# A change to a kernel

A Trainium2 kernel in raw Bass. Each change is traced through the code before it is run; then its result is given, and at the end why.

## The inputs

From the reference program:

~~~python
D_MODEL = 1024
BATCH = 1
SEQ = 256
DEPTH = 2
HEAD_DIM = 64
MIX_WIDTH = D_MODEL
N_HEADS_A = (MIX_WIDTH // 2) // (2 * HEAD_DIM)
DV_A = 2 * HEAD_DIM
N_HEADS_B = (MIX_WIDTH // 2) // HEAD_DIM
DILATED_PATTERNS = ((128, 1), (512, 4), (2048, 16))
N_HEADS_C = (MIX_WIDTH // 2) // HEAD_DIM
MOBA_BLOCK = 256
MOBA_TOPK = 3
MOBA_Q_CHUNK = 16
N_HEADS_D = (MIX_WIDTH // 2) // HEAD_DIM
FORGET_BIAS_INIT = 4.0
Q_BLOCK = 128
NUM_BUCKETS = 32
MAX_DISTANCE = 128
N_BIAS_HEADS = max(N_HEADS_A + N_HEADS_B, N_HEADS_C)
D_FF = -(-8 * D_MODEL // (3 * 256)) * 256
LN_EPS = 1e-5
DEEPNORM_ALPHA = (2 * DEPTH) ** 0.25
DEEPNORM_BETA = (8 * DEPTH) ** -0.25
ATTN_SCALE = HEAD_DIM ** -0.5
AB_SIZES = [N_HEADS_A * 2 * HEAD_DIM, N_HEADS_A * 2 * HEAD_DIM, N_HEADS_A * DV_A,
            N_HEADS_B * HEAD_DIM, N_HEADS_B * HEAD_DIM, N_HEADS_B * HEAD_DIM]
CD_SIZES = [N_HEADS_C * HEAD_DIM] * 3 + [N_HEADS_D * HEAD_DIM] * 3 + [N_HEADS_D]
IN_AB = sum(AB_SIZES)
NA_KH = 8
def setup_inputs(seed=0):
    out = dict(first_inputs(seed))
    for name, value in second_inputs(seed + 1).items():
        if name != "x":
            out[name + "_2"] = value
    return out
def setup_inputs(seed=0):
    import zlib
    import numpy as np
    out = dict(_drawn_inputs(seed))
    spreads = {}
    factors = {'b_ada': 3.955,
     'diff_subln_g': 8.0,
     'forget_b': 32.056,
     'b_ada_2': 2.797,
     'norm_g_2': 8.0,
     'qk_norm_g_2': 8.0,
     'na_rpb_2': 8.0,
     'wa_sink_2': 8.0}
    for name, (base, spread) in spreads.items():
        noise = np.random.default_rng([zlib.crc32(name.encode()), seed]).standard_normal(out[name].shape)
        drawn = base * np.exp(spread * noise) if base else spread * noise
        out[name] = jnp.asarray(drawn.astype(out[name].dtype))
    for name, factor in factors.items():
        out[name] = (out[name] * factor).astype(out[name].dtype)
    return out
~~~

## The kernel

This version passes the check below. Parts that the changes do not touch are left out, as marked.

~~~python
from contextlib import ExitStack
import numpy as np
import concourse.bass as bass
from concourse import mybir
F32 = mybir.dt.float32
F32R = mybir.dt.float32r
ALU = mybir.AluOpType
ACT = mybir.ActivationFunctionType
AX = mybir.AxisListType
P = 128
D = 1024
NT = D // P
T = 256
# ... lines 14 to 17 left out
CW = 256
# ... lines 19 to 90 left out
        at = self.total
        self.total += n
        return at
class At:
    def __init__(self, reg, u, unroll, n):
        self.reg, self.u, self.unroll, self.n = reg, u, unroll, n
    def __call__(self, f):
        first = f(self.u)
        if self.reg is None:
            return first
        steps = [f(self.u + self.unroll * k) for k in range(self.n)]
        by = steps[1] - steps[0]
        assert all(b - a == by for a, b in zip(steps, steps[1:])), steps
        return self.reg * by + first if by else first
def each(eng, lo, hi, unroll, body, chain=None, links=0):
    for s in range(lo, hi):
        body(At(None, s, 1, 1))
class Chain:
    def __init__(self, eng, sem):
        self.eng, self.sem, self.k, self.reg, self.per = eng, sem, 0, None, 0
    def enter(self, reg, per):
        self.reg, self.per, self.start = reg, per, self.k
    def leave(self, n):
        assert self.k - self.start == self.per, (self.k - self.start, self.per)
        self.k, self.reg = self.start + n * self.per, None
    def mark(self, ins):
        self.k += 1
        ins.then_inc(self.sem, 1)
        return self.k
    def wait(self, k):
        self.eng.wait_ge(self.sem, self.reg * self.per + k if self.reg is not None else k)
    def link(self, ins):
        self.wait(self.mark(ins))
class Chunk:
# ... lines 125 to 131 stand in the diff
class Stage:
    def __init__(self, kind, *, ada=None, bias=None, bias_in=None, chunks=None, diff=None,
                 first=None, gain=None, gain_b=None, gate=None, groups=None, h_wait=None, half=None, hidden=None,
                 hi=None, host=None, items=None, koff=None, ktile=None, last_ln=None, layer=None, hosted=None,
                 mm=None, n=None, name=None, nblk=None, need=None, normed=None, o_wait=None, out=None, pairs=None,
                 q_in=None, qoff=None, qtile=None, ready=None, rmm=None, ro=None, root=None, rows=None, sums=None, scale=None,
                 shift=None, silu=None, sink=None, sq=None, steps=None, take=None, unroll=None, vblk=None,
                 vcol=None, vrow=None, vw=None, what=None, x=None, x_out=None, a32=None, halves=None, sub=None):
        self.kind, self.ada, self.bias, self.bias_in = kind, ada, bias, bias_in
        self.chunks, self.diff, self.first, self.gain, self.gain_b = chunks, diff, first, gain, gain_b
        self.gate, self.groups, self.h_wait, self.half, self.hidden = gate, groups, h_wait, half, hidden
        self.hi, self.host, self.items, self.koff, self.ktile = hi, host, items, koff, ktile
        self.last_ln, self.layer, self.hosted, self.mm, self.n = last_ln, layer, hosted, mm, n
        self.name, self.nblk, self.need, self.normed, self.o_wait, self.out = name, nblk, need, normed, o_wait, out
        self.pairs, self.q_in, self.qoff, self.qtile, self.ready = pairs, q_in, qoff, qtile, ready
        self.rmm, self.ro, self.root, self.rows, self.sums, self.scale = rmm, ro, root, rows, sums, scale
        self.shift, self.silu, self.sink, self.sq, self.steps = shift, silu, sink, sq, steps
        self.take, self.unroll, self.vblk, self.vcol, self.vrow = take, unroll, vblk, vcol, vrow
        self.vw, self.what, self.x, self.x_out, self.a32 = vw, what, x, x_out, a32
        self.halves, self.sub = halves, sub
class Group:
    def __init__(self, n, tally, done):
        self.n, self.tally, self.done = n, tally, done
class Item:
    def __init__(self, what, chunk, grp, host, n):
        self.what, self.chunk, self.grp, self.host, self.n = what, chunk, grp, host, n
class Rows:
    def __init__(self, chunks, host, grp):
        self.chunks, self.host, self.grp = chunks, host, grp
# ... lines 161 to 174 left out
def _build(nc, ctx, a, c, out):
# ... lines 176 to 200 left out
    ACC = sb("ada_partial", [P, 2, 2, AW])
# ... lines 202 to 312 left out
    CHUNKS, PIECES, GROUPS, ADA = [], [], [], []
    W = {"ada": [a["w_ada"][0], a["w_ada"][1], a["w_ada_2"][0], a["w_ada_2"][1]]}
# ... lines 315 to 317 left out
    def chunk(kind, w, k0, kt, c0, cw=CW, order=None):
        ch = Chunk(len(CHUNKS), kind, w, k0, kt, c0, cw, order)
        CHUNKS.append(ch)
        if kind == "g":
            for k in range(0, kt, PIECE):
                pc = Piece(len(PIECES), ch, k, min(PIECE, kt - k))
                PIECES.append(pc)
                ch.pieces.append(pc)
# ... lines 326 to 337 left out
        m, at = ch.order
        return 1 if m < 2 or (m == 3 and at * AW >= 5 * D) else 2
    def ada_chunk():
        m, k = ada_at["m"], ada_at["c"]
        ch = chunk("a", view(W["ada"][m]), AK * (k % AG), AK, AW * (k // AG), AW, order=(m, k // AG))
        ADA.append(ch)
        ada_at["c"] += 1
        if ada_at["c"] == ADA_CHUNKS[m]:
            ada_at.update(m=m + 1, c=0)
        return ch
    PLAN = []
# ... lines 349 to 366 left out
        kind = it.what[0]
        return [12] if kind == "kv" else [(0 if kind == "q" else 8) + it.what[1] + j for j in range(2)] \
            if kind in "qk" else []
    def add(kind, **k):
        now = dict(h_wait=h_ready.total, o_wait=o_done.total, x=x_ready.total,
                   bias_in=bias_in.total, last_ln=False)
        PLAN.append(Stage(kind, **{**now, **k}))
        return PLAN[-1]
    def ada_run(n):
        add("ada", chunks=[ada_chunk() for _ in range(n)], hosted=len(ADA))
    def need(ada, last):
        n = sum(ADA_CHUNKS[:ada]) + D // CW * (last + 1)
        assert n <= len(ADA), (n, len(ADA))
        return n // AG
    def mod(kind, ada, shift, scale, n, gain=None, gain_b=None, last_ln=False):
        s = add(kind, ada=ada, shift=shift, scale=scale, n=n, gain=gain, gain_b=gain_b, last_ln=last_ln,
                need=None if last_ln else need(ada, max(shift, scale)))
# ... lines 384 to 386 left out
            s.rstd = rstd_sq.take(1)
            if kind == "rms":
                s.quarters, s.spread, s.copied = rstd_in.take(1), rstd_mm.take(4), rstd_cp.take(2)
            if kind == "ln":
                s.mean, s.cen = mean_mm.take(1), centred.take(8)
        if kind == "ln":
            s.x_out = x_ready.take(1)
        if not last_ln:
            s.src = mod_src.take(8) if kind != "mod" else None
            s.hi, s.h = mod_hi.take(8), h_ready.take(8)
            s.xn = x_norm.take(8) if kind == "ln" else None
    def ffn(w_in, w_out, n, ada, gate, half, hosted, first):
        steps, host = [], hosted
        for s in range(NF // 2):
            g = chunk("g", view(w_in), 0, KC, CW * s)
            a1 = ada_chunk() if host and len(ADA) < sum(ADA_CHUNKS) else None
            u = chunk("g", view(w_in), 0, KC, DFF + CW * s)
            steps.append(Step(g=g, u=u, host=a1, gg=group("act"), ug=group("dve")))
        done = len(ADA) if steps[-1].host is None and host else None
        add("ffn_in", hosted=done, n=n, steps=steps, silu=silu_g.take(11), a32=act32.take(11), hi=act_hi.take(11),
            ready=act_ready.take(11), host=host)
        groups = []
        for m in range(4):
            cs = [chunk("g", view(w_out), k, min(KC, NF - k), CW * m) for k in range(0, NF, KC)]
            groups.append(Rows(chunks=cs, host=ada_chunk() if steps[-1].host and m < 3 else None,
                               grp=group("dve")))
        add("proj", n=n, groups=groups, ada=ada, gate=gate, half=half, hidden=True, first=first,
# ... lines 414 to 421 stand in the diff
            need=need(ada, gate))
    def qkv(w, items, n, hosted, q_n, layer):
        st = add("qkv", n=n, items=[], ready=h_ready.total, first=n == T, layer=layer)
        for c0, what in items:
            if what[0] == "forget":
                st.items.append(Item(what=what, chunk=None, grp=None, host=None, n=n))
            else:
                ch = chunk("g", view(w), 0, KC, c0)
                host = ada_chunk() if len(st.items) < hosted else None
                st.items.append(Item(what=what, chunk=ch, grp=group("act"), host=host,
                                     n=q_n if what[0] == "q" else n))
        st.done = ev_act.total
        if layer >= 2:
            st.sq, st.sums, st.root, st.rstd = qn_sq.take(13), qn_sums.take(13), qn_root.take(4), qn_rstd.take(4)
            st.rows = {t: q_n if t < 8 else n for t in range(13)}
            st.mm, st.take = {}, {}
            for at in sorted(QK_AT):
                for what in QK_AT[at]:
                    if what[0] in ("spread", "rope", "dup"):
                        st.mm[what], st.take[what] = qn_mm.take(1), qn_read.take(1)
            st.bias_in = bias_in.total + 16 * 34
        st.hosted = len(ADA)
        state.update(q_in=st.done, normed=None, hosted=st.hosted)
    def heads(qtile, ktile, vcol, out, bias, sink=None, diff=False, nblk=lambda qt: 4, qoff=0, koff=0, vblk=0,
              vrow=640, vw=P):
        return [Half(n=0, p=p, qt=qt, nb=nblk(qt), q=qtile(p), k=ktile(p), qoff=qoff, koff=koff, vblk=vblk,
# ... lines 448 to 455 stand in the diff
            h.u, h.ex = scores.take(2), exp_done.take(2)
            h.mx, h.sc = nmax.take(2), scaled.take(1)
            h.sk = sink_done.take(2) if h.sink is not None else None
            h.pb = probs.take(h.units)
            h.second = second.take(1) if h.diff else None
            h.pv = pv_done.take(1)
            h.o = o_done.take(1) if h.qt else o_done.total
        for n, h in enumerate(halves):
            h.tu, h.cp = turned.take(h.slots), copied.take(h.slots)
            if sub and n == sub[1]:
                s.sub_cp = copied.take(2)
        at = 0
        for h in halves:
            h.pt = at
            at += h.slots
    def causal_heads(q, k, vcol, out_tile, bias, diff=False):
        return heads(lambda p: q + p, lambda p: k + p, lambda p: vcol + P * p, lambda p: out_tile + p, bias,
                     diff=diff, nblk=lambda qt: qt + 1, vrow=D)
    def t5(h0):
        def bias(p, hh, qt):
            at = T * h0(p, hh) + (P if qt == 0 else 0)
            return BT[:, at:at + P * (qt + 1)]
        return bias
    add("setup")
    ada_run(8)
    mod("mod", 0, 0, 1, T)
# ... lines 482 to 491 stand in the diff
    mod("ln", 1, 0, 1, T, gain=8, gain_b=40)
    qkv(a["w_in_cd"][0],
        [(0, ("q", 0)), (256, ("q", 2)), (3072, ("forget",)), (512, ("k", 0)), (768, ("k", 2)), (1024, ("v", 0)),
         (1280, ("v", 256)), (1536, ("q", 4)), (1792, ("q", 6)), (2048, ("k", 4)), (2304, ("k", 6)),
         (2560, ("v", 512)), (2816, ("v", 768))], T, 10, T, 1)
    add("bias", what="t5", rows=(12, 8), take=bias_in.take(16 * 9))
    attention(causal_heads(0, 0, 0, 0, t5(lambda p, hh: 2 * p + hh))
              + causal_heads(4, 4, 512, 4, lambda p, hh, qt: CAUSAL[:, T - P * (qt + 1):T]))
    FORGET = PLAN[-1].halves[8:]
    w_out(a["w_o"][1], T, 1, 2, True, 3)
    mod("ln", 1, 3, 4, T, gain=16, gain_b=48)
    ffn(a["w_ffn_in"][1], a["w_ffn_out"][1], T, 1, 5, False, True, True)
    mod("ln", 1, 0, 0, T, gain=24, gain_b=56, last_ln=True)
    for l in range(DEPTH):
        last = l == DEPTH - 1
        n = 2 * T
        mod("rms", 2 + l, 0, 1, n, gain=64 + 24 * l)
        ffn(a["w_ffn_up_2"][l, 0], a["w_ffn_down_2"][l, 0], n, 2 + l, 2, True, True, False)
        mod("rms", 2 + l, 3, 4, n, gain=64 + 24 * l + 8)
        qkv(a["w_in_2"][l],
            [(1024, ("k", 0)), (2048, ("kv",)), (1280, ("k", 2)), (512, ("q", 4)), (768, ("q", 6)), (0, ("q", 0)),
             (256, ("q", 2)), (1536, ("v", 0)), (1792, ("v", 256))], n, 2 if last else 5, T if last else n, 2 + l)
        add("bias", what="na", layer=l, take=bias_in.take(16 * 34))
        state["normed"] = qn_read.total
        halves = heads(lambda p: p, lambda p: p, lambda p: P * p, lambda p: p,
                       lambda p, hh, qt: BT[:, 512 * (2 * p + hh) + T * qt:512 * (2 * p + hh) + T * qt + T])
        halves += heads(lambda p: 4 + p, lambda p: 5 + p // 2, lambda p: 512 + HD * (p // 2), lambda p: 4 + p,
                        lambda p, hh, qt: WINDOW[:, qt, :], sink=lambda p: 8 * l + 2 * p, vw=HD)
        if not last:
            one = dict(nblk=lambda qt: 2, qoff=T, koff=T, vblk=2, bias=None)
            halves += heads(lambda p: p, lambda p: p, lambda p: P * p, lambda p: p, **one)
            halves += heads(lambda p: 4 + p, lambda p: 5 + p // 2, lambda p: 512 + HD * (p // 2), lambda p: 4 + p,
                            sink=lambda p: 8 * l + 2 * p, vw=HD, **one)
        attention(halves)
# ... lines 526 to 530 left out
    assert len(ADA) == sum(ADA_CHUNKS), len(ADA)
# ... lines 532 to 553 left out
    def wait_slot(eng, at, f):
        if f(at.u).n < RAW:
            return
        before = lambda s: CHUNKS[f(s).n - RAW]
        if before(at.u).kind == "g":
            wait_split(eng, at, lambda s: before(s).pieces[-2])
            if at.reg is not None:
                eng.sem_inc(sp_waited, 1)
            wait_split(eng, at, lambda s: before(s).pieces[-1])
# ... lines 563 to 574 left out
    def _(sp):
# ... lines 576 to 592 left out
        def bias(s, part, parts):
            if part == 0:
                sp.wait_ge(skew_out, 48)
                sp.wait_ge(region_free, 1)
                sp.wait_ge(h_ready.sem, s.h_wait)
                if s.what == "na":
                    sp.wait_ge(na_out, 16)
            if s.what == "t5":
                h0, n = s.rows
                tiles = [(CAUSAL[:, :], c["neg_causal"])]
                for r in range(0, P, T5_COPIES):
                    src = bass.AP(t5_dram.tensor, h0 * BIAS_L + P - 1 - r,
                                  [[N_T5 * BIAS_L - 1, T5_COPIES], [BIAS_L, n], [1, T]])
                    tiles.append((BT[r:r + T5_COPIES, 0:n * T].rearrange("p (h k) -> p h k", h=n), src))
            else:
                tiles, row = [], NA_ROWS * NA_WIDTH
                for q in range(4):
                    half, qt = q % 2, q // 2
                    for h in range(NA_H):
                        src = bass.AP(na_dram.tensor, (s.layer * NA_H + h) * row + (3 - q) * NA_WIDTH + 63,
                                      [[NA_LINE - 1, 64], [NA_WIDTH, 4], [1, 64]])
                        dst = BT[64 * half:64 * half + 64, 512 * h + T * qt:512 * h + T * qt + T]
                        tiles.append((dst.rearrange("p (i k) -> p i k", i=4), src))
                if part == 0:
                    for dst, src in ((SPREAD, c["head_spread"]), (COS[:, :], c["cos"]), (SIN[:, :], c["sin"]),
                                     (dup[0][:, :], c["dup0"]), (dup[1][:, :], c["dup1"])):
                        sp.dma_start(dst, src).then_inc(spread_in, 16)
                tiles += [(NEIGH[:, :], c["neg_neighbour"]), (WINDOW[:, :, :].rearrange("p q k -> p (q k)"), c["neg_window"])]
# ... lines 621 to 627 stand in the diff
                for it in s.items:
                    if it.chunk:
                        load_one(it.chunk)
                    parts = 7 if s.layer < 2 else 5
                    if 2 <= s.items.index(it) < 2 + parts:
                        bias(after, s.items.index(it) - 2, parts)
                    if it.host:
                        load_one(it.host)
            elif s.kind == "ffn_in":
                ffn_in(s)
            elif s.kind == "proj":
                for g in s.groups:
                    for ch in g.chunks:
                        load_one(ch)
                    if g.host:
                        load_one(g.host)
        sp.wait_ge(out_cp, 4)
        sp.dma_start(out.rearrange("a (q p) d -> p (a q) d", p=P), OUTR[:, :, :]).then_inc(out_dma, 16)
        sp.wait_ge(out_dma, 16)
    @block.gpsimd
    def _(pool):
        chain = Chain(pool, pool_chain)
        def const(dst, src):
            pool.dma_start(dst, src).then_inc(const_in, 16)
        def setup():
            for t in credited:
                pool.sem_inc(t.sem, t.credit)
# ... lines 655 to 685 left out
        for s in PLAN:
# ... lines 687 to 696 left out
            elif s.kind == "attn":
                if s.sub:
# ... lines 699 to 707 left out
    def _(pe):
        closed, one = {"at": 0}, At(None, 0, 1, 1)
# ... lines 710 to 715 left out
        def ada(at, f):
            close(f(at.u).raw_order)
        def close(a):
            while closed["at"] < a // AG:
                sum_rows(closed["at"])
                closed["at"] += 1
        def sum_rows(g):
            nv = vectors(ADA[AG * g])
# ... lines 724 to 726 left out
            for v in range(nv):
                part = ACC[:, g % 2, v, :].rearrange("p (j q i) -> p j q i", q=4, i=32)
                for q in range(4):
                    o = B_ADA[32 * q:32 * q + 32, P * v:P * v + P].rearrange("p (j i) -> p j i", i=32)
                    ins = mm(o, ones[:, 0:32], part[:, :, q, :], True, True)
# ... lines 732 to 737 left out
        def features(at, f, grp, kt_all, k_base, xh, xl, n, width=2, left=None, ready=None, hook=None):
            ch = f(at.u)
            for i, pc in enumerate(ch.pieces):
                wait_split(pe, at, lambda s: f(s).pieces[i])
# ... lines 742 to 756 left out
        def tokens(ch, grp, n, col, cw, bank_of, at_col):
            def part(wh, wl, k, kk):
                for tt in range(n // P):
                    o = bank_of(tt)[:, at_col(tt):at_col(tt) + cw]
                    first = kk == 0 and at_col(tt) == 0
                    h, lo = HH[:, kk, tt * P:(tt + 1) * P], HL[:, kk, tt * P:(tt + 1) * P]
                    mm(o, h, wh[:, k, col:col + cw], first, False)
# ... lines 764 to 766 left out
            return part
# ... lines 768 to 796 left out
        def qkv(s):
            for i, it in enumerate(s.items):
# ... lines 799 to 808 left out
                wait_bank(one, lambda _: grp)
                pair = PAIR[grp.n % 2]
                if it.what[0] == "v":
                    part = tokens(ch, grp, s.n, 0, CW, lambda tt: pair[tt // 2], lambda tt: CW * (tt % 2))
                    features(one, lambda _: ch, grp, KC, 0, HH, HL, s.n, 0, part, hook=hook)
                elif it.what[0] == "kv":
                    part = tokens(ch, grp, s.n, P, P, lambda tt: pair[1], lambda tt: P * tt)
                    features(one, lambda _: ch, grp, KC, 0, HH, HL, s.n, 1, part, ready=ready, hook=hook)
                else:
                    features(one, lambda _: ch, grp, KC, 0, HH, HL, it.n, ready=ready, hook=hook)
                if it.host:
                    ada(one, lambda _: it.host)
            if s.hosted:
                close(s.hosted)
        def ffn_in(s):
            def step(at, ready=None):
                wait_bank(at, lambda k: s.steps[k].gg)
                features(at, lambda k: s.steps[k].g, s.steps[at.u].gg, KC, 0, HH, HL, s.n, ready=ready)
                if s.steps[at.u].host:
                    ada(at, lambda k: s.steps[k].host)
                wait_bank(at, lambda k: s.steps[k].ug)
                features(at, lambda k: s.steps[k].u, s.steps[at.u].ug, KC, 0, HH, HL, s.n)
            step(At(None, 0, 1, 1), modulated(s.h_wait))
            each(pe, 1, 11, unroll(s), step)
            if s.hosted:
                close(s.hosted)
        def proj(s, norm):
# ... lines 836 to 841 stand in the diff
            def two(at):
                for b in range(2):
                    grp = lambda k: s.groups[2 * k + b]
                    wait_bank(at, lambda k: grp(k).grp)
                    for j in range(len(grp(0).chunks)):
                        features(at, lambda k: grp(k).chunks[j], grp(at.u).grp, kt, KC * j, xh, xl, s.n,
                                 ready=hidden if s.hidden and at.u == 0 and b == 0 else None)
                    if grp(at.u).host:
                        ada(at, lambda k: grp(k).host)
                    if b or at.u:
                        sums(norm, 2 * at.u + b - 1, s.groups[2 * at.u + b - 1].grp.done)
            for k in range(2):
                two(At(None, k, 1, 1))
            if s.hosted:
                close(s.hosted)
        def setup():
            pe.wait_ge(cond_in, 16 * 4)
            pe.transpose(B_ADA[:, 0:24], ROWS[0][0:24, :], ident[0:24, 0:24]).then_inc(setup_mm, 1)
            pe.wait_ge(rows_in, 16 * 10)
            at = 0
            for r in ROWS:
                n = r.shape[0]
                ins = pe.transpose(BANK[0][:, at:at + n], r[:, :], ident[0:n, 0:n])
                at += n
            ins.then_inc(setup_mm, 1)
            pe.wait_ge(const_in, 16 * 9)
            mm(BANK[2][0:N_T5, 0:BIAS_L], TABLE[:, :], ONEHOT[:, :], True, True).then_inc(setup_mm, 1)
# ... lines 869 to 909 left out
        def busy(n):
            for _ in range(n):
# ... lines 912 to 930 left out
        def attn(s):
            def busy(h, n):
                after_sub = s.sub and h.n in (s.sub[1] + 1, s.sub[1] + 2)
                for _ in range(n if h.nb < 4 and h.vrow == D and not after_sub else 0):
# ... lines 935 to 994 left out
            hs = s.halves
            score(hs[0])
            score(hs[1])
            for i, h in enumerate(hs):
# ... lines 999 to 1004 left out
                if s.sub and i == s.sub[1]:
# ... lines 1006 to 1014 left out
        for before, s, after in zip([None] + PLAN, PLAN, PLAN[1:] + [None]):
            if s.kind == "setup":
                setup()
            elif s.kind == "ada":
                for ch in s.chunks:
                    ada(one, lambda _, ch=ch: ch)
                    if ch is s.chunks[6]:
                        turn_tokens()
                close(s.hosted)
# ... lines 1024 to 1031 left out
            elif s.kind == "attn":
                attn(s)
# ... lines 1034 to 1036 left out
    def _(act):
        chain = Chain(act, act_chain)
        late = list(range(SPLIT))
        one = At(None, 0, 1, 1)
# ... lines 1041 to 1047 left out
        def flush():
            while late:
                g = late.pop(0)
                split(one, lambda _: PIECES[g])
# ... lines 1052 to 1115 left out
        def modulate(s):
            act.wait_ge(ada_out, s.need)
            ad = AD[s.ada]
# ... lines 1119 to 1155 left out
        def qkv(s):
            if s.layer == 0:
                act.wait_ge(skew_out, 48)
            for i, it in enumerate(s.items):
# ... lines 1160 to 1162 left out
                for j, p in enumerate(it.chunk.pieces):
                    ahead(one, lambda _: p, split, late)
                    if s.layer >= 2:
                        qk_roots(s, i, j)
                used(one, lambda _: it.chunk.pieces[-1])
                pair, kind, n = PAIR[it.grp.n % 2], it.what[0], it.n
                if kind in "qk":
                    dst, t = (QB if kind == "q" else KB), it.what[1]
                    for j in range(2):
                        ins = act.activation(dst[:, t + j, 0:n], pair[j][:, 0:n], ACT.Copy,
                                             scale=-SCALE if s.first and kind == "q" else 1.0)
                elif kind == "v":
                    row = D if s.first else 640
# ... lines 1176 to 1187 left out
        def ffn_in(s):
# ... lines 1189 to 1193 left out
            def step(at):
                gg = s.steps[at.u].gg
                for i in range(KC // PIECE):
                    ahead(at, lambda k: s.steps[k].g.pieces[i], split, late)
                used(at, lambda k: s.steps[k].g.pieces[-1])
# ... lines 1199 to 1203 left out
                for i in range(KC // PIECE):
                    ahead(at, lambda k: s.steps[k].u.pieces[i], split, late)
# ... lines 1206 to 1208 left out
        def proj(s, norm):
            for m, g in enumerate(s.groups):
                for ch in g.chunks:
                    for p in ch.pieces:
                        ahead(one, lambda _: p, split, late)
                    if m and ch is g.chunks[0]:
                        squares(norm, m - 1, s.groups[m - 1].grp.done)
# ... lines 1216 to 1221 left out
        def attn(s):
            hs = s.halves
            def exp(h):
                first = 2 * (h.n % 2)
# ... lines 1226 to 1231 left out
                for hh in range(2) if h.sink is not None else ():
                    act.activation(ES[:, first + hh:first + hh + 1], SINK[:, h.sink + hh:h.sink + hh + 1], ACT.Exp,
                                   bias=NM[:, first + hh:first + hh + 1]).then_inc(sink_done.sem, 1)
                for hh in range(2):
                    j, nk = first + hh, P * h.nb
# ... lines 1237 to 1242 left out
                    slot = h.pt + k
                    act.wait_ge(turned.sem, h.tu + k + 1)
                    if slot >= 4:
                        reader = [g for g in hs if g.pt <= slot - 4 < g.pt + g.slots][0]
                        act.wait_ge(pv_done.sem, reader.pv + 1)
                    bank = B_T[(h.cp + k) % 2]
                    act.activation(PT[:, slot % 4, 0:nb, :], bank[:, 0:P * nb].rearrange("p (b n) -> p b n", n=P),
                                   ACT.Copy).then_inc(copied.sem, 1)
            def sub_squares():
                for j in range(2):
                    act.wait_ge(o_done.sem, hs[4 * j + 3].o + 1)
                    act.activation(T1[:, j, :].rearrange("p (t n) -> p t n", t=2), OF[:, 2 * j:2 * j + 2, :], ACT.Square
                                   ).then_inc(sub_sq, 1)
            def sub_roots():
                for j in range(2):
                    act.wait_ge(sub_mm, j + 1)
                    ins = act.activation(T2[:, j, :], B_T[(s.sub_cp + j) % 2][:, :], ACT.Sqrt, bias=EPS[:, 0:1],
                                         scale=1.0 / P)
                    ins.then_inc(copied.sem, 1)
                act.wait_ge(copied.sem, s.sub_cp + 2)
                act.sem_inc(sub_rt, 1)
            exp(hs[0])
            for i, h in enumerate(hs):
                if i + 1 < len(hs):
                    exp(hs[i + 1])
                copy(h)
                if s.sub and i == s.sub[0]:
# ... lines 1270 to 1275 stand in the diff
            elif s.kind == "ada":
                flush()
            elif s.kind in ("mod", "ln", "rms"):
                if s.kind != "mod":
                    stats(s, before)
                if not s.last_ln:
                    modulate(s)
                else:
                    context()
                if s.kind == "mod":
                    lambdas()
            elif s.kind == "qkv":
                qkv(s)
            elif s.kind == "ffn_in":
                ffn_in(s)
            elif s.kind == "proj":
                proj(s, after)
            elif s.kind == "attn":
                attn(s)
            elif s.kind == "finish":
                for b in (0, 2):
                    act.wait_ge(out_mm, b + 1)
                    act.activation(OUTR[:, b // 2, 0:512], BANK[b][:, :], ACT.Copy).then_inc(out_cp, 1)
    @block.vector
    def _(dve):
        chain = Chain(dve, dve_chain)
        late = list(range(SPLIT))
        closed = {"read": 0, "acc": [0, 0]}
        one = At(None, 0, 1, 1)
        def split(at, f):
            split_low(dve, at, f)
        def flush():
            while late:
                g = late.pop(0)
# ... lines 1310 to 1320 stand in the diff
                    dve.wait_ge(ada_sum, g - 1)
            w, nv = raw_ap(ch.n, AK, AW), vectors(ch)
            for k in range(AK * part // parts, AK * (part + 1) // parts):
                for v in range(nv):
                    acc = ACC[:, g % 2, v, :]
                    i = first + k if ch.order[0] < 2 else 8 + 2 * (first + k) + v
                    if first + k == 0:
                        ins = dve.tensor_scalar(acc, w[:, k, :], SILU_C[:, i:i + 1], None, ALU.mult)
                    else:
                        chain.wait(closed["acc"][v])
                        ins = dve.scalar_tensor_tensor(out=acc, in0=w[:, k, :], scalar=SILU_C[:, i:i + 1], in1=acc,
                                                       op0=ALU.mult, op1=ALU.add)
                    closed["acc"][v] = chain.mark(ins)
            if part == parts - 1:
                chain.wait(closed["acc"][nv - 1])
                dve.sem_inc(ada_used, 1)
        def ahead_of(at, f, host=None, hook=None):
            n = len(f(at.u).pieces)
            for i in range(n):
                ahead(at, lambda k: f(k).pieces[i], split, late)
                if host:
                    ada(at, host, i, n)
                if hook:
                    hook(i)
        def close(a):
            while closed["read"] < a // AG:
                columns(closed["read"])
                closed["read"] += 1
        def columns(g):
            m, at = ADA[AG * g].order
            nv, n = vectors(ADA[AG * g]), AW // P
# ... lines 1352 to 1403 left out
        def norm(s):
            n, ad = s.n, AD[s.ada]
# ... lines 1406 to 1477 left out
                    ins = dve.tensor_tensor(HL[:, t, 0:n], full, HH[:, t, 0:n].bitcast(F32), ALU.subtract)
                ins.then_inc(h_ready.sem, 1)
            for t in range(NT + 1):
                if t < NT:
                    scaled_tile(t)
                if t and not s.last_ln:
                    low_tile(t - 1)
            if s.kind == "ln" and not s.last_ln:
                dve.wait_ge(x_norm.sem, s.xn + NT)
            if s.kind == "ln":
                dve.drain().then_inc(x_ready.sem, 1)
        def ffn_in(s):
            n = s.n
            def step(at):
                ahead_of(at, lambda k: s.steps[k].g, (lambda k: s.steps[k].host) if s.steps[at.u].host else None)
                ahead_of(at, lambda k: s.steps[k].u)
                used(at, lambda k: s.steps[k].u.pieces[-1])
                dve.wait_ge(silu_g.sem, at(lambda k: s.silu + k + 1))
                dve.wait_ge(act_ready.sem, at(lambda k: s.ready + k))
                pair = PAIR[s.steps[at.u].ug.n % 2]
                for j in range(2):
                    ins = dve.tensor_tensor(T2[:, j, 0:n], T1[:, j, 0:n], pair[j][:, 0:n], ALU.mult)
                ins.then_inc(act32.sem, 1)
                dve.wait_ge(act32.sem, at(lambda k: s.a32 + k + 1))
                dve.sem_inc(ev_dve.sem, 1)
            each(dve, 0, 11, 2, step)
            if s.hosted:
# ... lines 1505 to 1510 stand in the diff
                    ahead_of(one, lambda _: ch, (lambda _: g.host) if g.host and ch is g.chunks[-1] else None)
                used(one, lambda _: g.chunks[-1].pieces[-1])
                pair = PAIR[g.grp.n % 2]
                if m == 0 and s.half:
                    chain.link(dve.tensor_scalar(GS[:, :, 0:n // T], ad[:, 8 * s.gate:8 * s.gate + 8, 0:n // T], 0.5,
                                                 None, ALU.mult))
                if s.first:
                    for j in range(2):
                        t = 2 * m + j
                        ins = dve.tensor_scalar(T2[:, j, 0:n], pair[j][:, 0:n], ad[:, 8 * s.gate + t, :], None, ALU.mult)
                    chain.link(ins)
                    ins = dve.scalar_tensor_tensor(out=X[:, 2 * m:2 * m + 2, 0:n], in0=X[:, 2 * m:2 * m + 2, 0:n],
                                                   scalar=ALPHA, in1=T2[:, :, 0:n], op0=ALU.mult, op1=ALU.add)
                else:
                    for j in range(2):
                        t = 2 * m + j
                        for v in range(n // T):
                            cols = slice(v * T, v * T + T)
                            gate = GS[:, t, v:v + 1] if s.half else ad[:, 8 * s.gate + t, v:v + 1]
                            ins = dve.scalar_tensor_tensor(out=X[:, t, cols], in0=pair[j][:, cols], scalar=gate,
                                                           in1=X[:, t, cols], op0=ALU.mult, op1=ALU.add)
                chain.link(ins)
                dve.sem_inc(g.grp.tally.sem, 1)
            dve.sem_inc(x_ready.sem, 1)
            if s.hosted:
                close(s.hosted)
        def sub_norm():
# ... lines 1538 to 1588 left out
        def attn(s):
            dve.wait_ge(bias_in.sem, s.bias_in)
            hs = s.halves
            def maxima(h):
                first, nk = 2 * (h.n % 2), P * h.nb
                free = slice(T, nk) if h.nb == 4 else slice(0, nk) if h.bias is None else None
                marks = []
                for hh in range(2) if free else ():
                    j = first + hh
# ... lines 1598 to 1609 left out
                for hh in range(2) if h.bias else ():
                    j, w = first + hh, min(nk, T)
# ... lines 1612 to 1618 left out
            def row_scale(h):
# ... lines 1620 to 1625 left out
                first, nk = 2 * (h.n % 2), P * h.nb
                if h.diff:
                    p1 = PR[:, first + 1, 0:nk]
                    dve.tensor_scalar(p1, p1, RI[:, first + 1:first + 2], LAM[:, 4:5], ALU.mult, ALU.mult
                                      ).then_inc(second.sem, 1)
                else:
                    for hh in range(2):
                        p0 = PR[:, first + hh, 0:nk]
                        dve.tensor_scalar(p0, p0, RI[:, first + hh:first + hh + 1], None, ALU.mult
                                          ).then_inc(probs.sem, 1)
            def join(h):
                first, nk = 2 * (h.n % 2), P * h.nb
                dve.wait_ge(second.sem, h.second + 1)
                dve.scalar_tensor_tensor(out=PR[:, first, 0:nk], in0=PR[:, first, 0:nk], scalar=RI[:, first:first + 1],
                                         in1=PR[:, first + 1, 0:nk], op0=ALU.mult, op1=ALU.add).then_inc(probs.sem, 1)
            def take(h, pair):
                o = B_O[pair % 2][:, 0:T]
                dve.wait_ge(pv_done.sem, h.pv + 1)
                if h.diff:
                    dve.tensor_copy(OF[:, h.out, :], o).then_inc(o_done.sem, 1)
                else:
                    hi, lo = HH[:, h.out, h.qoff:h.qoff + T], HL[:, h.out, h.qoff:h.qoff + T]
                    chain.link(dve.tensor_copy(hi, o))
                    dve.tensor_tensor(lo, o, hi.bitcast(F32), ALU.subtract).then_inc(o_done.sem, 1)
            maxima(hs[0])
            maxima(hs[1])
            for i, h in enumerate(hs):
                row_scale(h)
                if i + 2 < len(hs):
# ... lines 1655 to 1665 stand in the diff
            elif s.kind == "ada":
                for ch in s.chunks:
                    ada(one, lambda _, ch=ch: ch)
                    if ch is s.chunks[2]:
                        parameters()
                flush()
                close(s.hosted)
                dve.wait_ge(setup_act, 4)
            elif s.kind in ("mod", "ln", "rms"):
                if s.need:
                    dve.wait_ge(ada_out, s.need)
                norm(s)
                if s.kind == "mod":
                    lambdas()
            elif s.kind == "qkv":
                for i, it in enumerate(s.items):
                    if it.what[0] == "forget":
                        forget_cum()
                        continue
                    ahead_of(one, lambda _: it.chunk, (lambda _: it.host) if it.host else None,
                             (lambda j: qk_norm(s, i, j)) if s.layer >= 2 else None)
                if s.hosted:
                    close(s.hosted)
            elif s.kind == "ffn_in":
                ffn_in(s)
            elif s.kind == "proj":
                proj(s)
            elif s.kind == "attn":
                attn(s)
# ... lines 1695 to 1718 left out
~~~

## The check

Each version is built for the chip and then run in the instruction-level simulator with its race detector on. The run must end, and the outputs must be finite and agree with the reference within bounds. A version can fail by a data race, a semaphore race, a deadlock, NaN or inf, wrong values, a read of memory that it has not written, or a refusal by the build. The simulator fills memory that was never written with NaN and refuses most reads of bytes that still belong to an earlier tile.

## Change 1, to the kernel above

~~~diff
--- before.py
+++ after.py
@@ -125,7 +125,7 @@
     def __init__(self, n, kind, weight, k0, kt, c0, cw, order):
         self.n, self.kind, self.weight = n, kind, weight
         self.k0, self.kt, self.c0, self.cw, self.order = k0, kt, c0, cw, order
-        self.pieces = []
+        self.pieces, self.carried = [], 0
 class Piece:
     def __init__(self, g, chunk, k0, kt):
         self.g, self.chunk, self.k0, self.kt = g, chunk, k0, kt
@@ -414,8 +414,10 @@
             ready=act_ready.total, x_out=x_ready.take(1),
             need=need(ada, gate))
     def w_out(w, n, ada, gate, first, hosted):
+        carried = len(ADA) if PLAN[-1].chunks else 0
         groups = [Rows(chunks=[chunk("g", view(w), 0, KC, CW * m)], host=ada_chunk() if m < hosted else None,
                        grp=group("dve")) for m in range(4)]
+        groups[0].chunks[0].carried = carried
         all_hosted = len(ADA) if ada in (0, 3) else None
         add("proj", hosted=all_hosted, n=n, groups=groups, ada=ada, gate=gate, half=False, hidden=False, first=first,
             ready=o_done.total, x_out=x_ready.take(1),
@@ -448,8 +450,9 @@
                      vcol=vcol(p), vw=vw, vrow=vrow, bias=bias and (lambda hh, p=p, qt=qt: bias(p, hh, qt)),
                      sink=None if sink is None else sink(p), diff=diff, out=out(p))
                 for p in range(4) for qt in range(2)]
-    def attention(halves, sub=None):
+    def attention(halves, sub=None, carried=0):
         s = add("attn", halves=halves, sub=sub, **state)
+        s.chunks = [ada_chunk() for _ in range(carried)]
         s.bias_in = bias_in.total
         for n, h in enumerate(halves):
             h.n = n
@@ -482,10 +485,10 @@
     qkv(a["w_in_ab"][0],
         [(0, ("q", 0)), (256, ("q", 2)), (512, ("k", 0)), (768, ("k", 2)), (1024, ("v", 0)), (1280, ("v", 256)),
          (1536, ("q", 4)), (1792, ("q", 6)), (2048, ("k", 4)), (2304, ("k", 6)), (2560, ("v", 512)),
-         (2816, ("v", 768))], T, 8, T, 0)
+         (2816, ("v", 768))], T, 4, T, 0)
     add("bias", what="t5", rows=(0, 12), take=bias_in.take(16 * 9))
     attention(causal_heads(0, 0, 0, 0, t5(lambda p, hh: p), diff=True)
-              + causal_heads(4, 4, 512, 4, t5(lambda p, hh: 4 + 2 * p + hh)), sub=(10, 11, 12))
+              + causal_heads(4, 4, 512, 4, t5(lambda p, hh: 4 + 2 * p + hh)), sub=(10, 11, 12), carried=4)
     w_out(a["w_o"][0], T, 0, 2, True, 4)
     mod("ln", 0, 3, 4, T, gain=0, gain_b=32)
     ffn(a["w_ffn_in"][0], a["w_ffn_out"][0], T, 0, 5, False, True, True)
@@ -621,7 +624,7 @@
             for dst, src in tiles[len(tiles) * part // parts:len(tiles) * (part + 1) // parts]:
                 sp.dma_start(dst, src).then_inc(bias_in.sem, 16)
         for s, after in zip(PLAN, PLAN[1:] + [None]):
-            if s.kind == "ada":
+            if s.kind in ("ada", "attn"):
                 for ch in s.chunks:
                     load_one(ch)
             elif s.kind == "qkv":
@@ -836,6 +839,7 @@
             xh, xl, kt = (AH, AL, NF) if s.hidden else (HH, HL, NT)
             if not s.hidden:
                 pe.wait_ge(o_done.sem, s.ready)
+                close(s.groups[0].chunks[0].carried)
             def hidden(kk):
                 if kk % 2 == 0:
                     pe.wait_ge(act_ready.sem, s.ready - NF // 2 + kk // 2 + 1)
@@ -1270,6 +1274,8 @@
                     sub_squares()
                 if s.sub and i == s.sub[1]:
                     sub_roots()
+            if s.chunks:
+                flush()
         for before, s, after in zip([None] + PLAN, PLAN, PLAN[1:] + [None]):
             if s.kind == "setup":
                 setup()
@@ -1310,11 +1316,11 @@
                 split(one, lambda _: PIECES[g])
         def used(at, f):
             dve.wait_ge(piece_used.sem, at(lambda s: f(s).g + SPLIT + 1))
-        def ada(at, f, part=0, parts=1):
+        def ada(at, f, part=0, parts=1, closing=True):
             ch = f(at.u)
             g, first = ch.raw_order // AG, ch.raw_order % AG * AK
             if part == 0:
-                if first and g > closed["read"]:
+                if closing and first and g > closed["read"]:
                     close(ch.raw_order)
                 wait_landed(dve, at, f)
                 if first == 0 and g >= 2:
@@ -1505,6 +1511,7 @@
                 close(s.hosted)
         def proj(s):
             n, ad = s.n, AD[s.ada]
+            close(s.groups[0].chunks[0].carried)
             dve.wait_ge(ada_out, s.need)
             for m, g in enumerate(s.groups):
                 for ch in g.chunks:
@@ -1655,11 +1662,15 @@
                     maxima(hs[i + 2])
                 if h.diff:
                     join(h)
+                if s.chunks:
+                    ada(one, lambda _: s.chunks[i // 4], i % 4, 4, False)
                 if i >= 3 and i % 2:
                     take(hs[i - 2], (i - 2) // 2)
                 if s.sub and i == s.sub[2]:
                     sub_norm()
             take(hs[-1], (len(hs) - 1) // 2)
+            if s.chunks:
+                flush()
         for s in PLAN:
             if s.kind == "setup":
                 setup()
~~~

### Trace

1. Hunks in the diff's order.
- `Chunk` gains `carried = 0`.
- `w_out` records `carried = len(ADA)` when the preceding stage holds chunks, and puts it on its first chunk.
- `attention` takes `carried` and makes that many ada chunks into `s.chunks`.
- Layer 0's qkv hosts 4 ada chunks instead of 8, and its attention carries 4.
- SP loads attention's chunks.
- PE closes carried groups in `proj` after its `o_done` wait.
- ACT flushes `late` after the attention.
- DVE's `ada` gains `closing`.
- DVE `proj` begins with `close`.
- DVE attention runs a quarter of a chunk per half and flushes at the end.
The buffers touched include the raw ring, `ACC`, `B_ADA`, `AD`, and the semaphores include `ada_used`, `ada_sum` and `ada_out`.

2. Is the ada chunk count kept? `ada_run(8)` makes chunks 0..7, qkv 8..11, attention 12..15 and `w_out` 16..19. Before, qkv made 8..15 and `w_out` 16..19. After `w_out` the count is 20 both ways, so the assertion on `len(ADA)` and all later plan positions hold.

3. Does `need` hold? For `w_out`, ada 0 and gate 2, `n = 4 * 3 = 12`, at most 20. qkv now has `s.hosted` 12, and both engines' `close(12)` cover exactly the groups that gate needs. `mod("ln", 0, 3, 4)` needs 4*5 = 20, and `all_hosted` is 20, closed at the end of `w_out`. Both are met.

4. The values of `AG` and `AK` are left out. Four chunks cover one D-wide vector, and one group covers the 8 contraction tiles, so (AG, AK, AW) = (2, 4, 512) fits, as does (4, 2, 1024). Both are followed.

5. Do the parts cover a chunk? `causal_heads` gives 4*2 halves, twice, so 16. At i=0 the call is chunk 12 part 0, at i=7 chunk 13 part 3, and at i=15 chunk 15 part 3. With AK=4, `range(AK * part // 4, ...)` gives one tile per part. With AK=2 the parts give none, one, none, one. Part 0 waits for landing in either case, and part 3 increments `ada_used` after `chain.wait`. The coverage is complete, and nothing reads the raw slot after the release.

6. Can DVE block on `ada_sum`, since PE sums nothing in attention? With AG=2, chunk 12 is g=6 and waits `ada_sum >= 5`; chunk 14 is g=7 and waits `>= 6`. PE's `close(12)` at the end of qkv sums groups 0..5, giving 6. With AG=4, g=3 waits for 2 and PE has given 3. Neither blocks. These waits also order the overwrite of `ACC[:, g % 2]` after PE read it.

7. What does `closing=False` avoid? At chunk 15, AG=2, `g=7 > closed["read"]=6` would run `columns(6)`, which needs a PE sum issued only in `proj`. The flag skips it. `closed["read"]` stays 6 and is caught up by `close(16)` in DVE `proj`.

8. At `proj`, PE waits `o_done`, then `close(16)` runs `sum_rows(6)` and `sum_rows(7)`. DVE has already incremented `ada_used` for chunk 15 during attention, before its last `take`. DVE then enters `proj` and runs `columns(6)` and `columns(7)`. If `sum_rows(7)` waits for the bank to be read, `columns(6)` is what DVE is executing, so the two alternate. The exact waits in `sum_rows` and `columns` are left out. PE reaches this code before any feature matmul that depends on DVE's `proj`, so no cycle is visible.

9. Does `B_ADA` share a bank with attention results? Its allocation is left out. The Trainium skill (PSUM) says accesses by two engines to one bank and quadrant must be guarded even at different addresses. The new sums start only after `pe.wait_ge(o_done.sem, s.ready)`, which covers every output `take`. By then scores, turned probabilities and outputs have been consumed. During attention no new PSUM access is made, since `ada` works between raw SBUF and `ACC`.

10. Next chunk: a16 is g=8 with AG=2 and waits `ada_sum >= 7`. PE's close gives 8 before it, and with AG=4, g=4 waits for 3 and PE gives 4. The hosted chunks continue as before.

11. Is each DVE accumulation ordered? `closed["acc"][v]` holds a chain value, and `chain.wait` precedes each read of `acc`. Other marks such as `take`'s `chain.link` only raise the count. The same-engine read-after-write that the Trainium skill (VectorE) warns about is covered.

12. The SP queue: the order is now qkv chunks, a12..a15, then w_out c0, a16, c1. c0's slot needs chunk n-RAW released. If `RAW` is 5 or more, that is a qkv chunk. If 4 or less, it is a carried chunk that DVE releases only in attention. Meanwhile `ahead` at qkv's last pieces reaches pieces `SPLIT` further on, inside w_out. Would ACT or DVE wait there for c0 before attention begins? That would be a cycle: SP waits for DVE's `ada_used`, DVE waits for c0.

13. The body of `ahead` and the values of `RAW` and `SPLIT` are left out. What is printed: `ahead(..., split, late)` takes `late`, although the initial entries are all flushed in the first ada stage before any `ahead` call. A list handed to it after that has a use only if it can defer pieces. The new `flush()` calls at the end of attention on both ACT and DVE would take such deferred pieces, after `ada_used` is given and before `proj`. Pieces are popped in order, so split counts keep order. The printed lines do not close this fully, but show no failure.

14. With deferral, does PE wait for a split that is issued too late? PE's attention uses no weight pieces. Its `proj` waits for the c0 split after `o_done`, and both flushes come before ACT and DVE enter `proj`. ACT's flush depends only on landing and used pieces.

15. Other attentions: `carried=0` makes `s.chunks = []`, falsy in every new test, and SP's loop is empty. `carried` on their first chunk is 0, so `close(0)` does nothing. FFN projections read the default 0. `Stage` sets `chunks` from its constructor, so the attribute exists for `PLAN[-1].chunks`.

16. `state["hosted"]` for layer 0's attention is now 12 instead of 16. If PE or DVE uses it to wait for closed groups, 12 is what has been closed; its use is left out.

17. Weighing: counts, `ACC` reuse, the group-closing order and the bank order agree. The riskiest point is the prefetch of w_out pieces behind the carried raw slots, which would be a deadlock if `ahead` did not defer; the riskiest new access is DVE's read and write of `ACC` inside attention, closed by `dve.wait_ge(ada_sum, g - 1)`. The forecast is a pass, with deadlock as the main alternative.

Verdict before the run: it passes the check (chance of passing: 71 in 100).

### Result

The version passed the check.

## Why change 1 passed

A near version deadlocked:

~~~text
DeadlockException: Deadlock detected!
simulate(): machine quiescent with 26 timeline(s) still parked — deadlock:
  core 0 I-1251: parked on SemWait { wait: SyncWait { sync_type: semaphore, id: 146, ant_name: Some("act_hi"), wait_mode: sem_ge_imm, wait_value: Some(1), wait_reg: None }, receive_overhead_ns: 35 }
  core 0 I-165: parked on SemWait { wait: SyncWait { sync_type: semaphore, id: 108, ant_name: Some("ada_used"), wait_mode: sem_ge_imm, wait_value: Some(16), wait_reg: None }, receive_overhead_ns: 0 }
[cut]
~~~

From that version to this one:

~~~diff
--- before.py
+++ after.py
@@ -1317,9 +1317,9 @@
         def used(at, f):
             dve.wait_ge(piece_used.sem, at(lambda s: f(s).g + SPLIT + 1))
-        def ada(at, f, part=0, parts=1):
+        def ada(at, f, part=0, parts=1, closing=True):
             ch = f(at.u)
             g, first = ch.raw_order // AG, ch.raw_order % AG * AK
             if part == 0:
-                if first and g > closed["read"]:
+                if closing and first and g > closed["read"]:
                     close(ch.raw_order)
                 wait_landed(dve, at, f)
@@ -1512,4 +1512,5 @@
         def proj(s):
             n, ad = s.n, AD[s.ada]
+            close(s.groups[0].chunks[0].carried)
             dve.wait_ge(ada_out, s.need)
             for m, g in enumerate(s.groups):
@@ -1663,5 +1664,5 @@
                     join(h)
                 if s.chunks:
-                    ada(one, lambda _: s.chunks[i // 4], i % 4, 4)
+                    ada(one, lambda _: s.chunks[i // 4], i % 4, 4, False)
                 if i >= 3 and i % 2:
                     take(hs[i - 2], (i - 2) // 2)
~~~

The easiest break is DVE closing a group inside attention. After qkv, `close(s.hosted)` with 12 has closed groups 0 to 5, since the shapes printed in `sum_rows` make `AG` 2. Chunk 15 then has `g` 7 and a non-zero `first`. The near version's `if first and g > closed["read"]:` therefore calls `close(15)`, which runs `columns(6)`.

PE sums group 6 only through `close(s.groups[0].chunks[0].carried)` in `proj`, after `pe.wait_ge(o_done.sem, s.ready)`, and DVE's remaining `take` calls produce `o_done`. That is a cycle. The rule comes from the code: two in-order streams must not each wait for something that the other issues later.

The near run parks a waiter on `ada_used` at 16, the release of chunk 15, which fits DVE stopped before that chunk's last part. The waiter is likely SP wanting the slot; the message does not name it. `act_hi` at 1 belongs to the later `ffn_in`.

Passing `False` as `closing` skips that close. Chunk 15 finishes, the takes follow, and DVE's new `close` in `proj` reads groups 6 and 7 beside PE's new `close`. The near version also lacks that DVE line, and no run separates the two edits. Most of the bodies of `columns` and `sum_rows`, with their waits, and the line that sets `AG` are left out. A chip run is not run.

The trace in hindsight. The forecast was right. Step 7 decided it: with `AG` 2, chunk 15 would run `columns(6)` while PE's sum waits in `proj`; step 8 supplied the paired closes. Step 4 is false where it says that (4, 2, 1024) fits. In `sum_rows` the output slice is `P` columns wide with `i=32`, so `j` is 4, and `ACC` is split as `(j q i)` with `q=4`, so `AW` is 512. Four chunks to a D-wide vector then make `AG` 2. With 4, chunk 15 would have `g` 3 and `closed["read"]` would be 3, so attention would not close early; the near deadlock agrees with 2. The `AG` 4 branches of steps 6 and 10 and the `AK` 2 branch of step 5 were not needed. Steps 8, 9, 12, 13 and 16 rested on left-out lines. The pass settles, for the simulator, the prefetch doubt of steps 12 and 13, the alternation in step 8 and the bank doubt in step 9. The closing step named the prefetch as riskiest, whereas the near run points to the early close.

To carry over. When accumulation chunks are moved into a stage whose partner engine issues the matching sums only afterwards, check by chunk number that no helper closes a group inside that stage, and that both engines close the carried groups in the next one.
